# A change to a kernel

A Trainium2 kernel in raw Bass. Each change is traced through the code before it is run; then its result is given, and at the end why.

## The inputs

From the reference program:

~~~python
D_MODEL = 2048
BATCH = 1
SEQ = 256
DEPTH = 1
MEM_LEN = 256
ROPE_THETA = 500000.0
EPS = 1e-6
Q_BLOCK = 128
NEG = -1e30
NSA_HEADS = 16
NSA_KV_HEADS = 4
NSA_HPG = NSA_HEADS // NSA_KV_HEADS
NSA_DK = 96
NSA_DV = 64
NSA_ROT = NSA_DK // 4
CMP_BLOCK = 32
CMP_STRIDE = 16
SEL_BLOCK = 64
SEL_TOPK = 16
WINDOW = 512
MLA_HEADS = 16
MLA_NOPE = 64
MLA_ROPE = 32
MLA_DV = 64
MLA_Q_RANK = 512
MLA_KV_RANK = 256
XA_HEADS = 4
XA_DIM = 128
D_FF = 4 * D_MODEL
SPLITS = (NSA_HEADS * NSA_DK,
          NSA_KV_HEADS * NSA_DK, NSA_KV_HEADS * NSA_DV,
          NSA_KV_HEADS * NSA_DK, NSA_KV_HEADS * NSA_DV,
          NSA_KV_HEADS * NSA_DK, NSA_KV_HEADS * NSA_DV,
          NSA_HEADS * 3,
          MLA_Q_RANK, MLA_KV_RANK, MLA_ROPE,
          D_MODEL, D_MODEL)
D_IN = (NSA_HEADS * NSA_DK + 3 * NSA_KV_HEADS * (NSA_DK + NSA_DV) + NSA_HEADS * 3
        + MLA_Q_RANK + MLA_KV_RANK + MLA_ROPE + 2 * D_MODEL)
PLE_DIM = 256
HEAD_DIM = 128
ATTN_HEADS = 8
def setup_inputs(seed=0):
    out = dict(first_inputs(seed))
    for name, value in second_inputs(seed + 1).items():
        if name != "x":
            out[name + "_2"] = value
    return out
def setup_inputs(seed=0):
    import zlib
    import numpy as np
    out = dict(_drawn_inputs(seed))
    spreads = {}
    factors = {'g_mix': 7.244,
     'cmp_pos_k': 8.0,
     'cmp_pos_v': 8.0,
     'mla_g_q': 8.0,
     'mla_g_kv': 8.0,
     'g_xattn': 8.0,
     'g_mem': 8.0,
     'g_mlp': 2.667,
     'q_norm_2': 8.0,
     'k_norm_2': 8.0,
     'g_ret_2': 3.051,
     'g_ple_2': 22.522,
     'b_ple_gate_2': 200.0}
    for name, (base, spread) in spreads.items():
        noise = np.random.default_rng([zlib.crc32(name.encode()), seed]).standard_normal(out[name].shape)
        drawn = base * np.exp(spread * noise) if base else spread * noise
        out[name] = __import__('jax').numpy.asarray(drawn.astype(out[name].dtype))
    for name, factor in factors.items():
        out[name] = (out[name] * factor).astype(out[name].dtype)
    return out
~~~

## The kernel

This version passes the check below. Parts that the changes do not touch are left out, as marked.

~~~python
from contextlib import ExitStack
import numpy as np
import concourse.bass as bass
from concourse import mybir
F32 = mybir.dt.float32
F32R = mybir.dt.float32r
BF16 = mybir.dt.bfloat16
ALU = mybir.AluOpType
ACT = mybir.ActivationFunctionType
AX = mybir.AxisListType
ds = bass.ds
P = 128
SEQ = 256
TT = SEQ // P
D = 2048
KT = D // P
COLS = 512
GKT = 4
# ... lines 19 to 23 left out
HEADS, KVH, DK, DV = 16, 4, 96, 64
HPG = HEADS // KVH
# ... lines 26 to 34 left out
QR, KVR, ROPE = 512, 256, 32
O_CKV = O_CQ + QR
O_KR = O_CKV + KVR
QKV = O_KR + ROPE
O_GA, O_GB = QKV, QKV + D
ROTA = DK // 4
NOPE = 64
CB, CS = 32, 16
NC = (SEQ - CB) // CS + 1
# ... lines 44 to 50 left out
CAUSAL = 3 * P
CONST = {}
# ... lines 53 to 82 left out
    seen = (np.arange(NC) * CS + CB - 1)[None, None, :] <= (
        np.arange(TT)[None, :, None] * P + np.arange(P)[:, None, None])
# ... lines 85 to 88 left out
    for name, (at, n) in CONST.items():
# ... lines 90 to 94 left out
    for tq, tk in ((0, 0), (1, 0), (1, 1)):
# ... lines 96 to 101 left out
    for name, (at, n) in CONST2.items():
# ... lines 103 to 109 left out
    def loop(self, n, body, first=0):
        for i in range(n):
            body(first + i)
def plan_items():
    items = []
    def add(kind, **what):
# ... lines 116 to 118 left out
        items.append(dict(kind=kind, n=n, p=p, u=u, **what))
        return n
    groups = [("nsa", g) for g in range(KVH)] + [("mla", g) for g in range(HEADS // 4)]
    def preps(i):
        if i >= len(groups):
            return []
        kind, g = groups[i]
        return [("q", kind, g, i % 2), ("k", kind, g, i % 2)]
    for what, kind, g, slot in preps(0):
        last = add("prep", what=what, fam=kind, g=g, slot=slot)
    for i, (kind, g) in enumerate(groups):
        nxt, need = preps(i + 1), last + 1
# ... lines 131 to 137 left out
        for j, (pair, br) in enumerate(todo):
# ... lines 139 to 146 left out
VHEAD = {"nsa": DV, "mla": DV}
BLOCKS = {f: ((0, 0), (1, 0), (1, 1)) for f in ("nsa", "mla")}
BLOCKS2 = BLOCKS["mla"]
KC_AT, KS_AT, KW_AT = 1, 16, 16 + SEQ
def score_cols(it, t):
    if it["fam"] == "nsa" and it["br"] == 1:
        return ((16, 16 + P), (32 + P, 32 + 3 * P))[t]
    bs = [b for b, (tq, _) in enumerate(BLOCKS[it["fam"]]) if tq == t]
    return bs[0] * P, (bs[-1] + 1) * P
def build(nc, a, out):
    items, calls = plan_items()
    total = 469
    ctx = ExitStack()
    with ctx:
        base = -(-nc.sbuf_base // 64) * 64
        KB = 1024
        def sb(name, shape, dtype, at):
            assert at % 4 == 0
            return nc.alloc_sbuf_tensor_at(name, shape, dtype, offset=base + at)
# ... lines 166 to 168 left out
        A_AT, B_AT, H_AT, W_AT = 64 * KB, 96 * KB, 128 * KB, 144 * KB
        ahi = sb("ahi", [P, KT, SEQ], F32R, A_AT)
        alo = sb("alo", [P, KT, SEQ], F32R, A_AT + 16 * KB)
        bhi = sb("bhi", [P, KT, SEQ], F32R, B_AT)
        blo = sb("blo", [P, KT, SEQ], F32R, B_AT + 16 * KB)
        h = sb("h", [P, TT, D], F32, H_AT)
        qkv = sb("qkv", [P, TT, QKV], F32, W_AT)
        P_AT = W_AT + 34464
        prob = sb("prob", [P, 2, 2, CAUSAL], F32, P_AT)
        probT = sb("probT", [P, 2, 2, CAUSAL], F32, P_AT + 6 * KB)
        qm = sb("qm", [P, TT, HEADS * DK], F32, P_AT + 12 * KB)
        C_AT = P_AT + 24 * KB
        chi = sb("chi", [P, 6, SEQ], F32R, H_AT)
# ... lines 182 to 190 stand in the diff
        k1T = sb("k1T", [DK, KVH, SEQ], F32, B_AT + 20 * KB)
        k2T = sb("k2T", [DK, KVH, SEQ], F32, B_AT + 24 * KB)
        w1v = sb("w1v", [DV, CB, DV], F32, P_AT + 12 * KB)
        w2k = sb("w2k", [DK, DK], F32, P_AT)
        w2v = sb("w2v", [DV, DV], F32, P_AT + 512)
# ... lines 196 to 231 left out
        def sc(name, shape, dtype=F32, parts=P):
            n = int(np.prod(shape)) * (2 if dtype == BF16 else 4)
            at = C_AT + small[0]
# ... lines 235 to 246 left out
        gsig = sc("gsig", [TT, HEADS, 3])
        kccT = sc("kccT", [NB4], parts=DK)
        negmax = sc("negmax", [2, 4])
# ... lines 250 to 261 stand in the diff
        junk = sc("junk", [COLS], BF16)
        qss = sc("qss", [2, TT * H2])
        qrs = sc("qrs", [3, TT * H2])
        def const(name):
            at, n = CONST[name]
            return con[:, at:at + n]
        def const2(name):
            at, n = CONST2[name]
            return con2[:, at:at + n]
        ident = const("ident")
        acc = [ctx.enter_context(nc.psum_tensor(f"acc{s}", [P, 2 * COLS], F32)) for s in range(2)]
        tb = [ctx.enter_context(nc.psum_tensor(f"tb{s}", [P, 2 * COLS], F32)) for s in range(2)]
        def sem(name):
            return ctx.enter_context(nc.semaphore(name))
        x_in = [sem(f"x_in{n}") for n in range(4)]
        first_in = [sem(f"first_in{k}") for k in range(GKT - 1)]
        warm, first_turn, first_whi, first_wlo, first_ahi, first_lo = map(sem, ("warm", "first_turn", "first_whi", "first_wlo", "first_ahi", "first_lo"))
        half_done, half_logit, half_sig, half_ready = map(sem, (
            "half_done", "half_logit", "half_sig", "half_ready"))
        const_in, gmix_in, gains_in, cmpw_in, h_in, mem_in = map(sem, (
            "const_in", "gmix_in", "gains_in", "cmpw_in", "h_in", "mem_in"))
        gfin_in, con2_in, ple_in, out_done, setup = map(sem, (
            "gfin_in", "con2_in", "ple_in", "out_done", "setup"))
        raw_in = [sem(f"raw_in{s}") for s in range(RAW)]
        w_hi, w_lo, mm_done = sem("w_hi"), sem("w_lo"), sem("mm_done")
        acc_free = [sem(f"acc_free{s}") for s in range(2)]
        turn_ready, turn_hi, turned = sem("turn_ready"), sem("turn_hi"), sem("turned")
        small_ready = sem("small_ready")
        ssq_done, var_ready, rstd_ready = sem("ssq_done"), sem("var_ready"), sem("rstd_ready")
        h_ready = sem("h_ready")
        hid_ready = sem("hid_ready")
        a_link, v_link = sem("a_link"), sem("v_link")
        cmp_t, cmp_pos, cmp_h, cmp_in, cmp_th, cmp_g, cmp_o, cmp_end = map(sem, (
            "cmp_t", "cmp_pos", "cmp_h", "cmp_in", "cmp_th", "cmp_g", "cmp_o", "cmp_end"))
        mla_ready, gsig_ready = sem("mla_ready"), sem("gsig_ready")
        front, prep_done, exp_done = sem("front"), sem("prep_done"), sem("exp_done")
        cmp_mask, cmp_sub, cmp_exp = sem("cmp_mask"), sem("cmp_sub"), sem("cmp_exp")
        cmp_p, cmp_pt, cmp_pts, cmp_pv, cmp_done = map(sem, (
# ... lines 300 to 305 stand in the diff
        fill_free, gate_b0 = sem("fill_free"), sem("gate_b0")
        mm_half, w_hi_half = sem("mm_half"), sem("w_hi_half")
        xa_front, xa_prep, xa_max, xa_exp, xa_pt, xa_pts, xa_ptv, xa_v, xa_pv, xa_o = map(sem, (
            "xa_front", "xa_prep", "xa_max", "xa_exp", "xa_pt", "xa_pts", "xa_ptv", "xa_v", "xa_pv", "xa_o"))
        mo_turn, mo_heads, mo_front, mo_max, mo_exp, mo_pt, mo_pts, mo_ptv, mo_pv, mo_o = map(sem, (
            "mo_turn", "mo_heads", "mo_front", "mo_max", "mo_exp", "mo_pt", "mo_pts", "mo_ptv", "mo_pv", "mo_o"))
        re_turn, re_heads, re_front, re_dec, re_pv, re_o = map(sem, (
# ... lines 313 to 334 left out
        G_FILL, G_XV, FILL_KT, FILL_COLS = 43, 111, 8, 256
        FILL_UNITS = 2 * KT
        ga0 = qkv[:, :, O_CQ:O_CQ + COLS]
        gb0 = qkv[:, :, O_KC:O_KC + COLS]
# ... lines 339 to 350 stand in the diff
                for _ in range(FILL[m]):
                    seen += 1
                    if seen % FILL_KT == 0:
                        at[m] = seen // FILL_KT
            return at
        FILL_ENDS = fill_ends()
        def fronts(m):
            return sum(it["kind"] != "cmp" for it in items[:m + 1])
        DEPTH = 3
# ... lines 360 to 373 left out
        def v2(ap):
            return ap.rearrange("p (t n) -> p t n", t=2)
        @block.sync
        def _(sp):
# ... lines 378 to 415 left out
            def gates(i):
                at, at_a, at_b = i * COLS - COLS, i * COLS + (O_GA - COLS), i * COLS + (O_GB - COLS)
# ... lines 418 to 470 left out
        def _(pool):
            with nc.allow_non_contiguous_dma(reason="small rows"):
# ... lines 473 to 479 left out
                pool.dma_start(prow[:, 0:DK], a["cmp_pos_k"]).then_inc(gains_in, 16)
                pool.dma_start(prow[:, DK:DK + DV], a["cmp_pos_v"]).then_inc(gains_in, 16)
                pool.wait_ge(mm_done, 12)
                pool.dma_start(w1k[:, :, :], a["cmp_w1_k"].rearrange("(j d) n -> d j n", d=DK)).then_inc(cmpw_in, 16)
                pool.dma_start(w1v[:, :, :], a["cmp_w1_v"].rearrange("(j d) n -> d j n", d=DV)).then_inc(cmpw_in, 16)
                pool.dma_start(w2k[:, :], a["cmp_w2_k"]).then_inc(cmpw_in, 16)
# ... lines 486 to 492 stand in the diff
                               ).then_inc(gfin_in, 16)
                pool.wait_ge(mm_done, 247)
                pool.dma_start(con2[:, :], a["const2"]).then_inc(con2_in, 16)
                for n, g in enumerate(("q_norm_2", "k_norm_2")):
                    pool.dma_start(qkg[:, n, :], a[g].rearrange("(a n) -> a n", a=1).to_broadcast([P, D2])
# ... lines 498 to 503 left out
        def _(pe):
            w = Walk()
            def turn(srcs, wait=None, into=None):
                if wait:
                    wait()
                if w.n["turn"] >= 2:
                    pe.wait_ge(turned, w.val("turn", -1))
                for n, src in enumerate(srcs):
                    last = nc.tensor.transpose((into or tb[w.n["turn"] % 2])[:, n * P:(n + 1) * P], src, ident)
                last.then_inc(turn_ready, 1)
                w.n["turn"] += 1
            def pieces(src, c0, n=GKT):
                return [src[:, t, c0 + k * P:c0 + (k + 1) * P] for k in range(n) for t in range(TT)]
# ... lines 517 to 534 left out
            def chunk(hi, lo, kts=KT, kt0=0, cols=COLS, hook=None, need=(), groups=None, head=None):
                groups = groups or max(1, kts // GKT)
                gk = kts // groups
                fresh()
                hooks = hook if isinstance(hook, dict) else {groups // 2: hook} if hook else {}
                for j in range(groups):
                    if j in hooks:
                        hooks[j]()
                    if j in need:
                        pe.wait_ge(turned, w.val("turn", -need[j] if isinstance(need, dict) else 0))
                    pe.wait_ge(w_hi, w.val("group", 1))
                    products(w.n["chunk"], 0, cols, *(head if head and j == 0 else (hi, lo)),
                             [kt0 + j * gk + k for k in range(gk)], w.n["group"] % SPLIT, 0, cols, j == 0, j == groups - 1,
                             between=lambda: pe.wait_ge(w_lo, w.val("group", 1))).then_inc(mm_done, 1)
                    w.n["group"] += 1
                w.n["chunk"] += 1
            AHEAD = {0: 2, 1: 1, 2: 1, 3: 0}
# ... lines 552 to 666 left out
            def value_of(it, hd, t):
                f, g = it["fam"], it["g"]
                if f == "nsa":
                    o = (O_VS if it["br"] == 1 else O_VW) + g * DV
                    return qkv[:, t, o:o + DV]
                return vm[:, t, hd * DV:(hd + 1) * DV]
            filled = [0]
            def fill(n):
                for u in range(filled[0], filled[0] + n):
                    if u == KT:
                        pe.wait_ge(fill_free, 1)
                    unit(u, G_FILL, tb[1][:, COLS:2 * COLS], ahi, alo)
                filled[0] += n
            def unit(u, g0, into, act_hi, act_lo):
# ... lines 681 to 685 left out
                for t in range(TT):
                    o = into[:, t * FILL_COLS:(t + 1) * FILL_COLS]
                    hi, lo = (x[:, kt, t * P:(t + 1) * P] for x in (act_hi, act_lo))
                    nc.tensor.matmul(o, hi, whi[:, g % SPLIT, wc], start=kt == 0 and t == 0, stop=False,
                                     skip_group_check=True)
                    nc.tensor.matmul(o, hi, wlo[:, g % SPLIT, wc], start=False, stop=False, skip_group_check=True)
                    last = nc.tensor.matmul(o, lo, whi[:, g % SPLIT, wc], start=False, stop=kt == KT - 1,
                                            skip_group_check=True)
# ... lines 694 to 696 left out
            def attend(ready):
                ms = list(calls[0])
# ... lines 699 to 701 left out
                def front_of(m):
# ... lines 703 to 718 left out
                    else:
                        pe.wait_ge(prep_done, it["need"])
# ... lines 721 to 723 left out
                        for n in range(2):
# ... lines 725 to 729 left out
                            for t in range(TT):
                                at, end = score_cols(it, t)
                                nk = end - at
                                if it["br"] == 1:
                                    at, nk = at - NC, nk + NC
# ... lines 735 to 739 left out
                    last.then_inc(front, 1)
                def middle_of(m):
# ... lines 742 to 748 stand in the diff
                        if items[m - 1]["kind"] == "cmp":
                            pe.wait_ge(cmp_pts, items[m - 1]["n"] + 1)
                        for n in range(2):
                            for b in range(len(BLOCKS[it["fam"]])):
# ... lines 753 to 755 left out
                    elif it["kind"] == "cmp":
                        pe.wait_ge(cmp_p, it["n"] + 1)
                        pe.wait_ge(pts_done, it["p"])
                        pe.wait_ge(ptv_done, it["p"])
                        for t in range(TT):
                            last = nc.tensor.transpose(tb[0][:, t * COLS + CAUSAL:(t + 1) * COLS],
                                                       pc[:, t, :, :].rearrange("p h c -> p (h c)"), ident)
                        last.then_inc(cmp_pt, 1)
                def end_of(m):
# ... lines 765 to 793 stand in the diff
                    if m <= ms[-1]:
                        front_of(m)
                    if ms[0] <= m - deep:
                        end_of(m - deep)
                    if ms[0] <= m - deep + 1 <= ms[-1]:
                        middle_of(m - deep + 1)
# ... lines 800 to 807 stand in the diff
                    if c is not None:
                        taken_by(pe, c)
                    if extra:
                        pe.wait_ge(*extra)
                turn(pieces(src, n * COLS), wait)
            def gates(i, last=False):
                mixed_turn = lambda n: (lambda: turn_chunk(mixed, n, C_MIX + 4 * n + 1)) if last else None
                chunk(ahi, alo)
# ... lines 816 to 828 stand in the diff
            chunk(mhi, mlo, hook=lambda: (turn_chunk(memt, 0, extra=(mem_in, 16)), turn_chunk(memt, 1)))
            chunk(mhi, mlo, hook=lambda: (turn_chunk(memt, 2), turn_chunk(memt, 3)))
            chunk(mhi, mlo, hook=lambda: (turn_chunk(h, 0, C_OUT), turn_chunk(h, 1, C_OUT + 1)))
            chunk(bhi, blo, hook=lambda: (turn_chunk(h, 2, C_OUT + 2), turn_chunk(h, 3, C_OUT + 3)), need=(0,))
            def x_heads(src, into):
# ... lines 834 to 837 left out
            def x_scores(pair, into):
                for n in range(2):
                    hd = 2 * pair + n
# ... lines 841 to 852 left out
            def x_values(pair, into):
# ... lines 854 to 856 left out
                for n in range(2):
                    hd = 2 * pair + n
# ... lines 859 to 874 left out
            def x_turn_out(pair):
                turn(pieces(ox, 2 * pair * P, 2), lambda: pe.wait_ge(xa_o, pair + 1),
                     into=tb[1][:, pair * COLS:(pair + 1) * COLS])
# ... lines 878 to 1075 left out
        def _(act):
# ... lines 1077 to 1088 left out
            def block_of(n, hook=None, ev=None, early=False):
                def out():
                    act.wait_ge(mm_done, w.val("used", n))
                    ev()
                hooks = hook if isinstance(hook, dict) else {n // 2: hook} if hook else {}
                for j in range(n + 1):
                    if j in hooks:
                        hooks[j]()
                    if early and j == n - 1:
                        out()
                    if j < n:
                        conv(1)
                if ev and not early:
                    out()
                w.n["used"] += n
                w.n["chunk"] += 1
# ... lines 1105 to 1114 left out
            def turn(hi, kt0, n=GKT, g=None, src=None):
                act.wait_ge(turn_ready, w.val("turn", 1))
                src = src or tb[w.n["turn"] % 2]
                if g is None:
                    last = nc.scalar.activation(hi[:, kt0:kt0 + n, :].rearrange("p k n -> p (k n)"),
                                                src[:, 0:n * SEQ], ACT.Copy)
                else:
                    for k in range(n):
                        last = nc.scalar.activation(hi[:, kt0 + k, :], src[:, k * SEQ:(k + 1) * SEQ], ACT.Copy,
                                                    scale=g[:, k:k + 1])
                last.then_inc(turn_hi, 1)
                w.n["turn"] += 1
# ... lines 1127 to 1192 left out
            block_of(4, {1: lambda: (turn(chi, 0, 4, gT2[:, 0:4]), latent_squares(O_CQ, QR, R_CQ, 7)),
                         2: lambda: (turn(chi, 4, 2, gT2[:, 4:6]), latent_squares(O_CKV, KVR, R_CKV, 8)),
                         3: lambda: (root(R_CQ), root(R_CKV))},
                     ev=lambda: take(lambda t: ga0[:, t, :], ACT.Sigmoid, R_X))
# ... lines 1197 to 1210 left out
            def fill_out(half):
                act.wait_ge(mm_done, G_FILL + 2 * half + 2)
# ... lines 1213 to 1216 left out
                last.then_inc(fill_free, 1)
            def conv_half(half):
# ... lines 1219 to 1222 left out
                nc.scalar.activation(whi[:, g % SPLIT, part], raw[:, g % RAW, part], ACT.Copy
                                     ).then_inc(w_hi if half else w_hi_half, 1)
                w.n["group"] += half
            def fill_step(m):
                if m - 1 in FILL_ENDS:
                    if FILL_ENDS[m - 1] == 2:
                        fill_out(0)
# ... lines 1230 to 1239 stand in the diff
                        nc.scalar.activation(probT[:, p % 2, 0, :], tb[0][:, 0:len(BLOCKS[f]) * P],
                                             ACT.Copy).then_inc(pts_done, 1)
                    if m not in calls[0]:
# ... lines 1243 to 1246 left out
                    if it["kind"] == "prep":
# ... lines 1248 to 1258 left out
                        nc.scalar.activation((qT if it["what"] == "q" else kT)[0:d, it["slot"], k0:k0 + n],
                                             s[0:d, 0:n], ACT.Copy, scale=scale).then_inc(prep_done, 1)
                    elif it["kind"] == "cmp":
                        act.wait_ge(cmp_sub, it["n"] + 1)
                        nc.scalar.activation(pc_s[:, :, :, :], pc_s[:, :, :, :], ACT.Exp).then_inc(cmp_exp, 1)
                    elif it["kind"] == "attn":
                        act.wait_ge(max_done, it["n"] + 1)
                        p = it["p"]
                        for n in range(2):
                            for t in range(TT):
                                bs = [b for b, (tq, _) in enumerate(BLOCKS[f]) if tq == t]
                                at, end = bs[0] * P, (bs[-1] + 1) * P
                                c0, c1 = score_cols(it, t)
                                last = nc.scalar.activation(
                                    prob[:, p % 2, n, at:end], s[:, n * COLS + c0:n * COLS + c1], ACT.Exp,
# ... lines 1274 to 1279 stand in the diff
                mixed_turn = lambda n: (lambda: turn(mhi, 4 * n)) if last else None
# ... lines 1281 to 1295 stand in the diff
                turn(bhi, 4 * n, g=gain("g_mem")[:, 4 * n:4 * n + 4])
                squares(memt, R_MEM, n)
# ... lines 1298 to 1302 left out
            block_of(4, lambda: (xa_turn(2), xa_turn(3), root(R_XA)),
                     ev=lambda: take(lambda t: kvx[:, t, col(0)], r=R_MEM))
            def x_heads(n, dst, src, scale):
                act.wait_ge(xa_front, n)
                nc.scalar.activation(dst[:, 0, :], src[:, :], ACT.Copy, scale=scale).then_inc(xa_prep, 1)
# ... lines 1308 to 1316 left out
            def x_probs(pair, s):
                act.wait_ge(xa_pt, pair + 1)
                nc.scalar.activation(probTx[:, pair, 0, :], s[:, 0:COLS], ACT.Copy).then_inc(xa_pts, 1)
# ... lines 1320 to 1327 left out
            block_of(4, {3: lambda: x_heads(1, kTx, tb[0], 1.0)},
                     ev=lambda: take(lambda t: qx[:, t, :], r=R_XA), early=True)
# ... lines 1330 to 1451 left out
        def _(dve):
            w = Walk()
            V = nc.vector
            def link(ins):
                ins.then_inc(v_link, 1)
                w.n["link"] += 1
            def linked():
                dve.wait_ge(v_link, w.val("link"))
# ... lines 1460 to 1469 left out
            def block_of(n, hook=None, ev=None, early=False):
                def out():
                    dve.wait_ge(mm_done, w.val("used", n))
                    c = w.n["chunk"]
                    ev(acc[c % 2], acc_free[c % 2])
                hooks = hook if isinstance(hook, dict) else {n // 2: hook} if hook else {}
                for j in range(n + 1):
                    if j in hooks:
                        hooks[j]()
                    if early and j == n - 1:
                        out()
                    if j < n:
                        conv(1)
                if ev and not early:
                    out()
                w.n["used"] += n
                w.n["chunk"] += 1
            def turn(hi, lo, kt0, n=GKT, g=None, src=None):
                dve.wait_ge(turn_hi, w.val("turn", 1))
                src = src or tb[w.n["turn"] % 2]
                if g is None:
                    flat = lambda x: x[:, kt0:kt0 + n, :].rearrange("p k n -> p (k n)")
                    last = V.tensor_tensor(flat(lo), src[:, 0:n * SEQ], flat(hi).bitcast(F32), ALU.subtract)
                else:
                    for k in range(n):
                        last = V.scalar_tensor_tensor(lo[:, kt0 + k, :], src[:, k * SEQ:(k + 1) * SEQ],
                                                      g[:, k:k + 1], hi[:, kt0 + k, :].bitcast(F32),
                                                      ALU.mult, ALU.subtract)
                last.then_inc(turned, 1)
                w.n["turn"] += 1
# ... lines 1500 to 1568 left out
            half = ROTA // 2
# ... lines 1570 to 1631 left out
            def query_latent_rope(t):
# ... lines 1633 to 1635 left out
                c_, s_ = (cs[n][:, t:t + 1, :].to_broadcast([P, HEADS, bh]) for n in ("cosb", "sinb"))
                rope(qr[:, t, :, NOPE:NOPE + bh], qr[:, t, :, NOPE + bh:DK], c_, s_, scratch(rtmp2, HEADS, bh),
                     by=(mla_ready, t + 1))
            second_half(lambda t: kcat[:, t, 8:16, 0:NOPE], R_CKV, lambda s: s.rearrange("p (h d) -> p h d", d=NOPE))
# ... lines 1640 to 1649 stand in the diff
                if it["kind"] == "attn":
                    p, f = it["p"], it["fam"]
                    dve.wait_ge(front, fronts(m))
                    b4 = const("cadd").rearrange("p (t c) -> p t c", t=TT).unsqueeze(1).to_broadcast([P, 2, TT, NC])
# ... lines 1654 to 1666 left out
                elif it["kind"] == "cmp":
# ... lines 1668 to 1671 left out
                    linked()
                    V.tensor_tensor(fl(pc_s[:, :, :, :]), fl(pc_s[:, :, :, :]), wide(csum[:, 0, :]), ALU.subtract
                                    ).then_inc(cmp_sub, 1)
            def probs_of(m):
# ... lines 1676 to 1682 stand in the diff
                if it["kind"] == "attn":
                    dve.wait_ge(pt_done, it["n"] + 1)
                    V.tensor_copy(probT[:, p % 2, 1, :], tb[0][:, COLS:COLS + len(BLOCKS[f]) * P]).then_inc(ptv_done, 1)
# ... lines 1686 to 1741 stand in the diff
                    dve.wait_ge(w_hi, w.val("group", 1))
                else:
                    dve.wait_ge(w_hi_half, n)
                ins = V.tensor_tensor(wlo[:, g % SPLIT, part], raw[:, g % RAW, part],
# ... lines 1746 to 1748 left out
                w.n["group"] += half
            def attend():
                ms = calls[0]
                deep = DEPTH
# ... lines 1753 to 1759 stand in the diff
                        probs_of(m)
                    if m - 1 in FILL_ENDS:
# ... lines 1762 to 1767 stand in the diff
                block_of(4)
                mixed_turn = lambda n: (lambda: turn(mhi, mlo, 4 * n)) if last else None
                block_of(2, mixed_turn(0), ev=lambda s, done: (
                    dve.wait_ge(acc_free[(w.n["chunk"] - 1) % 2], w.val("chunk", -1, 2) + 1),
                    V.tensor_tensor(out_(), v2(s[:, :]), sga[:, :, :], ALU.mult).then_inc(done, 1)))
                block_of(4, mixed_turn(1))
                def second(s, done):
                    c = w.n["chunk"]
                    dve.wait_ge(acc_free[(c - 1) % 2], w.val("chunk", -1, 2) + 1)
                    dve.wait_ge(acc_free[c % 2], w.val("chunk", -2, 2) + 1)
                    link(V.tensor_tensor(sgb[:, :, :], v2(s[:, :]), sgb[:, :, :], ALU.mult))
# ... lines 1779 to 1788 stand in the diff
            def first_second(s, done):
                taken_by(dve, C_MIX)
                dve.wait_ge(gate_b0, 1)
# ... lines 1792 to 1799 stand in the diff
                turn(hi, lo, 4 * n, g=gain(g)[:, 4 * n:4 * n + 4])
            dve.wait_ge(h_in, 16)
            mem_turn = lambda n: gturn(bhi, blo, "g_mem", n)
# ... lines 1803 to 2013 left out
            def gud(pairs=4, first=False, last=False):
                for n in range(pairs):
                    def gate(s, done):
                        dve.wait_ge(gate_sig, w.val("gate", 1))
                        for t in range(TT):
                            ins = V.scalar_tensor_tensor(gsl[:, t, :], s[:, t * COLS:(t + 1) * COLS],
# ... lines 2020 to 2022 left out
                    def up(s, done):
                        dve.wait_ge(acc_free[(w.n["chunk"] - 1) % 2], w.val("chunk", -1, 2) + 1)
                        for t in range(TT):
                            ins = V.scalar_tensor_tensor(hid1[n % 2][:, t, :], s[:, t * COLS:(t + 1) * COLS],
# ... lines 2027 to 2106 left out
~~~

## The check

Each version is built for the chip and then run in the instruction-level simulator with its race detector on. The run must end, and the outputs must be finite and agree with the reference within bounds. A version can fail by a data race, a semaphore race, a deadlock, NaN or inf, wrong values, a read of memory that it has not written, or a refusal by the build. The simulator fills memory that was never written with NaN and refuses most reads of bytes that still belong to an earlier tile.

## Change 1, to the kernel above

~~~diff
--- before.py
+++ after.py
@@ -182,9 +182,9 @@
         clo = sb("clo", [P, 6, SEQ], F32R, H_AT + 6 * KB)
         qT = sb("qT", [P, 2, 4 * SEQ], F32, H_AT)
         kT = sb("kT", [P, 2, 4 * SEQ], F32, H_AT + 8 * KB)
-        kcat = sb("kcat", [P, TT, HEADS, DK], F32, B_AT)
-        vm = sb("vm", [P, TT, HEADS * DV], F32, B_AT + 12 * KB)
-        bdv = sb("bdv", [P, KVH, HPG * DV], F32, B_AT + 28 * KB)
+        kcat = sb("kcat", [P, TT, HEADS, DK], F32, B_AT + 16 * KB)
+        vm = sb("vm", [P, TT, HEADS * DV], F32, B_AT + 8 * KB)
+        bdv = sb("bdv", [P, KVH, HPG * DV], F32, B_AT)
         w1k = sb("w1k", [DK, CB, DK], F32, B_AT)
         v1T = sb("v1T", [DV, KVH, SEQ], F32, B_AT + 12 * KB)
         v2T = sb("v2T", [DV, KVH, SEQ], F32, B_AT + 16 * KB)
@@ -250,12 +250,11 @@
         sums = sc("sums", [4, 4])
         rinv = sc("rinv", [2, 4])
         csum = sc("csum", [4, 8])
-        o_tmp = nc.alloc_sbuf_tensor_at("o_tmp", [P, 2, TT, DV], F32, offset=base + B_AT + 20 * KB)
         rtmp = nc.alloc_sbuf_tensor_at("rtmp", [P, 4, TT * HEADS * ROPE // 2], F32, offset=base + P_AT + 4 * KB)
-        rtmp2 = nc.alloc_sbuf_tensor_at("rtmp2", [P, 4, HEADS * ROPE // 2], F32, offset=base + B_AT + 24 * KB)
-        pc_s = nc.alloc_sbuf_tensor_at("pc_s", [P, TT, HPG, NC], F32, offset=base + B_AT + 21 * KB)
-        pc = nc.alloc_sbuf_tensor_at("pc", [P, TT, HPG, 32], F32, offset=base + B_AT + 22 * KB)
-        pcT = nc.alloc_sbuf_tensor_at("pcT", [P, TT, P], F32, offset=base + B_AT + 23 * KB)
+        rtmp2 = nc.alloc_sbuf_tensor_at("rtmp2", [P, 4, HEADS * ROPE // 2], F32, offset=base + B_AT + 28 * KB)
+        pc_s = nc.alloc_sbuf_tensor_at("pc_s", [P, TT, HPG, NC], F32, offset=base + B_AT + 4 * KB)
+        pc = nc.alloc_sbuf_tensor_at("pc", [P, TT, HPG, 32], F32, offset=base + B_AT + 5 * KB)
+        pcT = nc.alloc_sbuf_tensor_at("pcT", [P, TT, P], F32, offset=base + B_AT + 6 * KB)
         grows = nc.alloc_sbuf_tensor_at("grows", [P, P], F32, offset=base + P_AT + 4 * KB)
         grows2 = nc.alloc_sbuf_tensor_at("grows2", [32, P], F32, offset=base + P_AT + 4608)
         prow = nc.alloc_sbuf_tensor_at("prow", [CB, DK + DV], F32, offset=base + P_AT + 5 * KB)
@@ -300,6 +299,7 @@
             "cmp_p", "cmp_pt", "cmp_pts", "cmp_pv", "cmp_done"))
         max_done, pt_done, pv_done, o_done = map(sem, ("max_done", "pt_done", "pv_done", "o_done"))
         pts_done, ptv_done = sem("pts_done"), sem("ptv_done")
+        scaled, o_hi, o_lo = sem("scaled"), sem("o_hi"), sem("o_lo")
         qk_var, qk_rstd, qk_ready, r_var, r_rstd, r_ready = map(sem, (
             "qk_var", "qk_rstd", "qk_ready", "r_var", "r_rstd", "r_ready"))
         gate_sig, out_ready, z_rstd = sem("gate_sig"), sem("out_ready"), sem("z_rstd")
@@ -339,12 +339,20 @@
         def fill_plan():
             plan = {m: 1 for m in calls[0] if m < 2 or items[m]["kind"] != "prep"}
             last = calls[0][-1]
-            for m in (last - 15, last - 16, last - 10, last - 6, last - 4, last - 2):
+            for m in (last - 15, last - 16, last - 10, last - 6):
                 del plan[m]
             plan.update({2: 2, 4: 2, last + 1: 1, last + 2: 1})
-            assert sum(plan.values()) == FILL_UNITS - 2
+            assert sum(plan.values()) == FILL_UNITS
             return plan
         FILL = fill_plan()
+        def group_of(it):
+            return it["g"] + (0 if it["fam"] == "nsa" else KVH)
+        def group_start(m):
+            it = items[m]
+            return it["kind"] == "attn" and it["pair"] == 0 and it["br"] in (0, 1)
+        def group_end(m):
+            it = items[m]
+            return it["kind"] == "attn" and it["pair"] == 1 and it["br"] in (0, 2)
         def fill_ends():
             at, seen = {}, 0
             for m in sorted(FILL):
@@ -486,7 +494,7 @@
                 pool.dma_start(w2v[:, :], a["cmp_w2_v"]).then_inc(cmpw_in, 16)
                 pool.wait_ge(pv_done, items[calls[0][-1]]["u"] + 1)
                 pool.dma_start(h[:, :, :], tok(a["x"])).then_inc(h_in, 16)
-                pool.wait_ge(turned, 14)
+                pool.wait_ge(turned, 10)
                 pool.dma_start(memt[:, :, :], tok(a["mem"])).then_inc(mem_in, 16)
                 pool.wait_ge(xa_pv, 2)
                 pool.dma_start(gfin[:, :], a["g_final"].rearrange("(a n) -> a n", a=1).to_broadcast([P, D])
@@ -742,7 +750,7 @@
                     it = items[m]
                     if it["kind"] == "attn":
                         p = it["p"]
-                        pe.wait_ge(exp_done, it["n"] + 1)
+                        pe.wait_ge(scaled, it["n"] + 1)
                         if it["n"] >= 1:
                             pe.wait_ge(pts_done, it["n"])
                             pe.wait_ge(ptv_done, p)
@@ -765,29 +773,29 @@
                     it = items[m]
                     if it["kind"] == "prep":
                         return
-                    u = it["u"]
-                    if u:
-                        pe.wait_ge(o_done, u)
+                    pairs_at = lambda n: tb[1][:, n * SEQ:(n + 1) * SEQ]
                     if it["kind"] == "cmp":
                         pe.wait_ge(cmp_pts, it["n"] + 1)
-                        for t in range(TT):
-                            last = nc.tensor.matmul(tb[1][:, t * HPG * DV:(t + 1) * HPG * DV],
-                                                    pcT[:, t, :], bdv[:, it["g"], :], start=True, stop=True)
+                        for pair in range(2):
+                            last = nc.tensor.matmul(pairs_at(pair), bdv[:, it["g"], pair * P:(pair + 1) * P],
+                                                    pcT[:, :, :].rearrange("p t i -> p (t i)"),
+                                                    start=False, stop=False, skip_group_check=True)
                         last.then_inc(pv_done, 1)
                     else:
                         f, p = it["fam"], it["p"]
-                        dv = VHEAD[f]
+                        first = group_start(m)
+                        if first and group_of(it):
+                            pe.wait_ge(o_done, group_of(it))
                         pe.wait_ge(ptv_done, p + 1)
                         pe.wait_ge(pts_done, it["n"] + 1)
-                        for n in range(2):
-                            hd = 4 * it["g"] + 2 * it["pair"] + n
-                            for t in range(TT):
-                                bs = [b for b, (tq, _) in enumerate(BLOCKS[f]) if tq == t]
-                                o = tb[1][:, (n * TT + t) * dv:(n * TT + t + 1) * dv]
-                                for b in bs:
-                                    last = nc.tensor.matmul(o, probT[:, p % 2, n, b * P:(b + 1) * P],
-                                                            value_of(it, hd, BLOCKS[f][b][1]),
-                                                            start=b == bs[0], stop=b == bs[-1])
+                        o = pairs_at(it["pair"])
+                        for tk in range(TT):
+                            for n in range(2):
+                                hd = 4 * it["g"] + 2 * it["pair"] + n
+                                last = nc.tensor.matmul(o[n * DV:(n + 1) * DV, tk * P:SEQ], value_of(it, hd, tk),
+                                                        probT[:, p % 2, n, 2 * tk * P:(2 + tk) * P],
+                                                        start=first and tk == 0, stop=it["br"] != 1 and tk == 1,
+                                                        skip_group_check=True)
                         last.then_inc(pv_done, 1)
                 deep = DEPTH
                 for m in range(ms[0], ms[-1] + 1 + deep):
@@ -800,8 +808,6 @@
                     fill(FILL.get(m, 0))
                 for m in ms[-2:]:
                     pe.wait_ge(*released(m))
-            def attended():
-                pe.wait_ge(o_done, items[-1]["u"] + 1)
             attend({("nsa", "q"): (cmp_in, 2), ("mla", "q"): (mla_ready, 2)})
             def turn_chunk(src, n, c=None, extra=None):
                 def wait():
@@ -816,13 +822,10 @@
                 chunk(bhi, blo, 8, hook=mixed_turn(0))
                 chunk(ahi, alo, hook=mixed_turn(1))
                 chunk(bhi, blo, 8, kt0=8, hook=mixed_turn(2))
-            turn(pieces(qkv, 0))
-            fill(2)
-            turn(pieces(qkv, 4 * P), into=acc[0])
-            chunk(bhi, blo, 8, need={0: 1, 1: 1},
-                  hook={1: lambda: (attended(), turn(pieces(qm, 0)))})
-            chunk(bhi, blo, 8, kt0=8, need={0: 1, 1: 0},
-                  hook={0: lambda: turn(pieces(qm, 4 * P), lambda: pe.wait_ge(fill_free, 2))})
+            for half in range(2):
+                chunk(bhi, blo, 8, kt0=8 * half,
+                      hook={j: lambda n=2 * half + j: pe.wait_ge(o_lo, n + 1) for j in range(2)})
+            pe.wait_ge(fill_free, 2)
             w.loop(2, gates)
             gates(3, last=True)
             chunk(mhi, mlo, hook=lambda: turn_chunk(mixed, 3, C_MIX + 13), need=AHEAD)
@@ -1230,10 +1233,28 @@
                     conv_half(0)
                 if m - 2 in FILL_ENDS:
                     conv_half(1)
+            def o_out(m):
+                it = items[m]
+                n = group_of(it)
+                act.wait_ge(pv_done, it["u"] + 1)
+                for t in range(TT):
+                    src = tb[1][:, 0:COLS].rearrange("p (k t i) -> p k t i", k=2, t=TT)[:, :, t, :]
+                    dst = (qkv if it["fam"] == "nsa" else qm)[:, t, 2 * it["g"] * P:2 * (it["g"] + 1) * P]
+                    last = nc.scalar.activation(dst.rearrange("p (k i) -> p k i", i=P), src, ACT.Copy)
+                last.then_inc(o_done, 1)
+            def o_rounded(n):
+                act.wait_ge(o_done, 2 * (n + 1))
+                for t in range(TT):
+                    src = (qkv if n < 2 else qm)[:, t, n % 2 * COLS:(n % 2 + 1) * COLS]
+                    last = nc.scalar.activation(bhi[:, 4 * n:4 * n + 4, t * P:(t + 1) * P],
+                                                src.rearrange("p (k i) -> p k i", i=P), ACT.Copy)
+                last.then_inc(o_hi, 1)
             def attend():
                 back = DEPTH - 1
                 for m in range(calls[0][0], calls[0][-1] + 1 + back):
                     fill_step(m)
+                    if m - DEPTH in calls[0] and group_end(m - DEPTH):
+                        o_out(m - DEPTH)
                     if m - back in calls[0] and items[m - back]["kind"] == "attn":
                         f, p = items[m - back]["fam"], items[m - back]["p"]
                         act.wait_ge(pt_done, items[m - back]["n"] + 1)
@@ -1274,6 +1295,8 @@
                                     bias=negmax[:, p % 2, n * TT + t:n * TT + t + 1],
                                     accum_out=sums[:, p % 4, n * TT + t:n * TT + t + 1])
                         last.then_inc(exp_done, 1)
+                    if m in (calls[0][-1] - 1, calls[0][-1]):
+                        o_rounded(m - calls[0][-1] + 1)
             attend()
             def gates(i, last=False):
                 block_of(4, None, lambda: take(lambda t: sga[:, t, :], ACT.Sigmoid, R_X))
@@ -1281,15 +1304,16 @@
                 block_of(2, mixed_turn(0))
                 block_of(4, mixed_turn(1), lambda: take(lambda t: sgb[:, t, :], ACT.Sigmoid, R_X))
                 block_of(2, mixed_turn(2))
-            turn(bhi, 0)
+            o_out(calls[0][-1])
             conv(1)
             w.n["used"] += 4
+            o_rounded(2)
+            o_rounded(3)
             fill_out(1)
-            turn(bhi, 4, src=acc[0])
             def second_gate():
                 nc.scalar.activation(gb0, gb0, ACT.Sigmoid).then_inc(gate_b0, 1)
-            block_of(2, {1: lambda: turn(bhi, 8)})
-            block_of(2, {0: lambda: turn(bhi, 12), 1: second_gate})
+            block_of(2)
+            block_of(2, {1: second_gate})
             w.loop(2, gates)
             gates(3, last=True)
             def mem_turn(n):
@@ -1640,10 +1664,6 @@
             query_latent_rope(0)
             second_half(lambda t: vm[:, t, col(1)], R_CKV)
             query_latent_rope(1)
-            def o_view(it):
-                hd = 4 * it["g"] + 2 * it["pair"]
-                src = qkv if it["fam"] == "nsa" else qm
-                return src[:, :, 0:HEADS * DV].rearrange("p t (h d) -> p h t d", d=DV)[:, hd:hd + 2]
             def front_of(m):
                 it = items[m]
                 s = acc[bank(m)]
@@ -1676,7 +1696,45 @@
                 it = items[m]
                 b4 = const("cmul").rearrange("p (t c) -> p t c", t=TT).unsqueeze(2).to_broadcast([P, TT, HPG, NC])
                 dve.wait_ge(cmp_exp, it["n"] + 1)
-                V.tensor_tensor(pc[:, :, :, 0:NC], pc_s[:, :, :, :], b4, ALU.mult).then_inc(cmp_p, 1)
+                flat = pc[:, :, :, 0:NC].rearrange("p t h c -> p (t h) c")
+                link(V.tensor_tensor(pc[:, :, :, 0:NC], pc_s[:, :, :, :], b4, ALU.mult))
+                linked()
+                link(V.tensor_reduce(csum[:, 1, :], flat, AX.X, ALU.add))
+                linked()
+                link(V.tensor_scalar(csum[:, 1, :], csum[:, 1, :], 1e-30, None, ALU.max))
+                linked()
+                link(V.reciprocal(csum[:, 2, :], csum[:, 1, :]))
+                linked()
+                link(V.tensor_tensor(csum[:, 3, :].rearrange("p (t h) -> p t h", t=TT),
+                                     csum[:, 2, :].rearrange("p (t h) -> p t h", t=TT),
+                                     gsig[:, :, HPG * it["g"]:HPG * (it["g"] + 1), 0], ALU.mult))
+                linked()
+                V.tensor_tensor(flat, flat, csum[:, 3, :].unsqueeze(2).to_broadcast([P, TT * HPG, NC]), ALU.mult
+                                ).then_inc(cmp_p, 1)
+            def scale_of(m):
+                it = items[m]
+                if it["kind"] != "attn":
+                    return
+                p = it["p"]
+                dve.wait_ge(exp_done, it["n"] + 1)
+                if it["n"]:
+                    dve.wait_ge(scaled, it["n"])
+                linked()
+                link(V.reciprocal(rinv[:, 0, :], sums[:, p % 4, :]))
+                linked()
+                r = rinv[:, 0, :].rearrange("p (n t) -> p n t", t=TT)
+                if it["fam"] == "nsa":
+                    if it["n"] == 0:
+                        dve.wait_ge(gsig_ready, 1)
+                    hd = 4 * it["g"] + 2 * it["pair"]
+                    link(V.tensor_tensor(rinv[:, 1, :].rearrange("p (n t) -> p n t", t=TT), r,
+                                         gsig[:, :, hd:hd + 2, it["br"]].rearrange("p t h -> p h t"), ALU.mult))
+                    linked()
+                    r = rinv[:, 1, :].rearrange("p (n t) -> p n t", t=TT)
+                for t in range(TT):
+                    x = prob[:, p % 2, :, t * P:(2 * t + 1) * P]
+                    last = V.tensor_tensor(x, x, r[:, :, t:t + 1].to_broadcast([P, 2, (t + 1) * P]), ALU.mult)
+                last.then_inc(scaled, 1)
             def middle_of(m):
                 it = items[m]
                 f, p, u = it.get("fam"), it["p"], it["u"]
@@ -1686,56 +1744,14 @@
                 elif it["kind"] == "cmp":
                     dve.wait_ge(cmp_pt, it["n"] + 1)
                     V.tensor_copy(pcT[:, :, :], v2(tb[0][:, :])[:, :, CAUSAL:COLS]).then_inc(cmp_pts, 1)
-            def end_of(m):
-                it = items[m]
-                if it["kind"] == "cmp":
-                    dve.wait_ge(cmp_p, it["n"] + 1)
-                    link(V.tensor_reduce(csum[:, 1, :], pc[:, :, :, 0:NC].rearrange("p t h c -> p (t h) c"),
-                                         AX.X, ALU.add))
-                    linked()
-                    link(V.tensor_scalar(csum[:, 1, :], csum[:, 1, :], 1e-30, None, ALU.max))
-                    linked()
-                    link(V.reciprocal(csum[:, 2, :], csum[:, 1, :]))
-                    linked()
-                    if it["n"] == 0:
-                        dve.wait_ge(gsig_ready, 1)
-                    link(V.tensor_tensor(csum[:, 3, :].rearrange("p (t h) -> p t h", t=TT),
-                                         csum[:, 2, :].rearrange("p (t h) -> p t h", t=TT),
-                                         gsig[:, :, HPG * it["g"]:HPG * (it["g"] + 1), 0], ALU.mult))
-                    dve.wait_ge(pv_done, it["u"] + 1)
-                    dve.wait_ge(o_done, it["u"])
-                    linked()
-                    g = it["g"]
-                    o = qkv[:, :, g * HPG * DV:(g + 1) * HPG * DV]
-                    src = tb[1][:, 0:TT * HPG * DV]
-                    each = src.rearrange("p (h d) -> p h d", d=DV)
-                    link(V.tensor_tensor(each, each, csum[:, 3, :].unsqueeze(2).to_broadcast([P, TT * HPG, DV]), ALU.mult))
-                    linked()
-                    V.tensor_tensor(o, o, v2(src), ALU.add).then_inc(o_done, 1)
-                elif it["kind"] == "attn":
-                    f, u = it["fam"], it["u"]
-                    dv = VHEAD[f]
-                    dve.wait_ge(pv_done, u + 1)
-                    src = tb[1][:, 0:4 * dv].rearrange("p (n t d) -> p n t d", n=2, t=TT)
-                    linked()
-                    if u:
-                        dve.wait_ge(o_done, u)
-                    link(V.reciprocal(rinv[:, 0, :], sums[:, it["p"] % 4, :]))
-                    linked()
-                    r = rinv[:, 0, :].rearrange("p (n t) -> p n t", t=TT)
-                    if f == "nsa":
-                        hd = 4 * it["g"] + 2 * it["pair"]
-                        link(V.tensor_tensor(rinv[:, 1, :].rearrange("p (n t) -> p n t", t=TT), r,
-                                             gsig[:, :, hd:hd + 2, it["br"]].rearrange("p t h -> p h t"), ALU.mult))
-                        linked()
-                        r = rinv[:, 1, :].rearrange("p (n t) -> p n t", t=TT)
-                    k = r.unsqueeze(3).to_broadcast([P, 2, TT, dv])
-                    if f == "nsa" and it["br"] == 2:
-                        link(V.tensor_tensor(o_tmp[:, :, :, :], src, k, ALU.mult))
-                        linked()
-                        V.tensor_tensor(o_view(it), o_view(it), o_tmp[:, :, :, :], ALU.add).then_inc(o_done, 1)
-                    else:
-                        V.tensor_tensor(o_view(it), src, k, ALU.mult).then_inc(o_done, 1)
+            def o_rest(n):
+                dve.wait_ge(o_hi, n + 1)
+                for t in range(TT):
+                    src = (qkv if n < 2 else qm)[:, t, n % 2 * COLS:(n % 2 + 1) * COLS]
+                    at = (slice(None), slice(4 * n, 4 * n + 4), slice(t * P, (t + 1) * P))
+                    last = V.tensor_tensor(blo[at], src.rearrange("p (k i) -> p k i", i=P), bhi[at].bitcast(F32),
+                                           ALU.subtract)
+                last.then_inc(o_lo, 1)
             def conv_half(half, n):
                 g, part = w.n["group"], slice(half * GSIZE // 2, (half + 1) * GSIZE // 2)
                 if half:
@@ -1753,7 +1769,7 @@
                 for m in range(ms[0], ms[-1] + 1 + deep):
                     if m <= ms[-1]:
                         front_of(m)
-                    for step, k in ((end_of, m - deep), (middle_of, m - deep + 1)):
+                    for step, k in ((scale_of, m - 1), (middle_of, m - deep + 1)):
                         if k in ms:
                             step(k)
                     if m in ms and items[m]["kind"] == "cmp":
@@ -1762,6 +1778,8 @@
                         conv_half(0, FILL_ENDS[m - 1])
                     if m - 2 in FILL_ENDS:
                         conv_half(1, FILL_ENDS[m - 2])
+                    if m in (ms[-1], ms[-1] + 1):
+                        o_rest(m - ms[-1])
             attend()
             def gates(i, last=False):
                 out_ = lambda: mixed[:, :, col(i) if isinstance(i, int) else ds(i * COLS, COLS)]
@@ -1779,10 +1797,10 @@
                     linked()
                     V.tensor_tensor(out_(), out_(), sgb[:, :, :], ALU.add).then_inc(done, 1)
                 block_of(2, mixed_turn(2), ev=second)
-            turn(bhi, blo, 0)
             conv(1)
             w.n["used"] += 4
-            turn(bhi, blo, 4, src=acc[0])
+            o_rest(2)
+            o_rest(3)
             def first_mixed(s, done):
                 taken_by(dve, C_GA0)
                 V.tensor_tensor(mixed[:, :, col(0)], v2(s[:, :]), ga0, ALU.mult).then_inc(done, 1)
@@ -1792,8 +1810,8 @@
                 link(V.tensor_tensor(gb0, v2(s[:, :]), gb0, ALU.mult))
                 linked()
                 V.tensor_tensor(mixed[:, :, col(0)], mixed[:, :, col(0)], gb0, ALU.add).then_inc(done, 1)
-            block_of(2, {1: lambda: turn(bhi, blo, 8)}, ev=first_mixed)
-            block_of(2, {0: lambda: turn(bhi, blo, 12)}, ev=first_second)
+            block_of(2, ev=first_mixed)
+            block_of(2, ev=first_second)
             w.loop(2, lambda i: gates(i + 1))
             gates(3, last=True)
             def gturn(hi, lo, g, n):
~~~

### Trace

1. Hunks in order.
 - SBUF map: `kcat` to B+16K, `vm` to B+8K, `bdv` to B+0, `rtmp2` to B+28K, `pc_s`/`pc`/`pcT` to B+4K/5K/6K; `o_tmp` dropped.
 - Semaphores `scaled`, `o_hi`, `o_lo` added.
 - `fill_plan` deletes four keys instead of six and asserts 32; `group_of`, `group_start`, `group_end` added.
 - Pool: the `memt` load waits `turned` 10 instead of 14.
 - PE: the middle waits `scaled`; the value products come out transposed, accumulated in `tb[1]` columns 0:512; `attended`, the four turns and the trailing `fill(2)` are removed; chunks wait `o_lo`.
 - ACT: `o_out` and `o_rounded` write `o_done`, `o_hi`, `bhi`.
 - DVE: the normalisation moves into `probs_of` and `scale_of`; `end_of` goes; `o_rest` writes `blo` and `o_lo`.

2. SBUF map, in bytes from B_AT. `bdv` is 4·4·64·4 = 4096, 0 to 4K. `pc_s` is 2·4·15·4 = 480 from 4K, `pc` 1024 from 5K, `pcT` 1024 from 6K to 7K. `vm` is 8192, 8K to 16K. `kcat` is 12288, 16K to 28K. `rtmp2` is 4096, 28K to 32K. These do not overlap one another. `w1k` holds 0 to 12K during compression, so `bdv` and `pc` now share its bytes. Is `bdv` written while `w1k` is still wanted? The writer of `bdv` is in left-out lines, so this stays open and carries no weight.

3. Early rounding into bytes still live? `o_rounded(0)` on ACT at m = last-1 writes `bhi` kt 0 to 3, bytes 0 to 4K, where `bdv` lay; `o_rounded(1)` writes 4K to 8K, where `pc_s`, `pc`, `pcT` lay. Both follow `act.wait_ge(o_done, 2)` and `4`, which are the ends of the NSA groups, reached after `pv_done` of those items. `o_rest(0)` and `(1)` write `blo` kt 0 to 7, bytes 16K to 24K, over `kcat`, whose last reader is the last key prep, several items earlier. `vm` at 8K to 16K is overwritten only by `o_rounded(2)` and `(3)`, after `o_out(calls[0][-1])` has waited for the last `pv_done`. That closes.

4. PSUM accumulation in `tb[1]` columns 0:512, one bank. At the first attention item of a group, pair 0, n = 0 writes partitions 0 to 63 and n = 1 partitions 64 to 127, each with start set at tk = 0. The Trainium skill's PSUM page states that such a start clears the bits of the whole bank on the quadrants written, so pair 1 at columns 256:512 finds clear bits and overwrites. tk = 0 uses probT columns 0:256 (blocks 0,0 and 1,0) into columns 0:256 of the pair; tk = 1 uses 256:384 into columns 128:256. The shapes agree: 64 value columns stationary, 256 or 128 moving. Between groups PE waits `o_done` at `group_of`, and ACT raises it in `o_out`. For group 1 the wait is 1, met by the end of group 0. Where `cmp` falls within the item order is left out.

5. `scale_of(m-1)` on DVE: it waits `exp_done` n+1, multiplies `prob` in place over t·128 to (2t+1)·128, that is 0:128 and 128:384, with 128 and 256 columns for t = 0 and 1; the shapes match. PE's transposes wait `scaled` n+1. `gsig_ready` is waited at n = 0 of the attention items; the compressed path in `probs_of` has no such wait of its own, and whether an earlier attention item precedes it depends on the hidden order.

6. The fill plan. The groups give 16 preps, 8 MLA attention items, and, with two branches and two pairs plus one `cmp` per NSA group, 20 NSA items: 44 items, last = 43. Non-prep items plus m = 0 and 1 make 30. Old: 30 - 6 = 24, plus keys 2 and 4 at two units each, plus last+1 and last+2, is 30 = 32 - 2, provided 2 and 4 are preps, which agrees with the passing assert. New: 30 - 4 + 4 + 2 = 32, so the new assert holds.

7. What do the ends become? `fill_ends` walks `sorted(FILL)` and sets `at[m] = seen // FILL_KT` at every eighth unit. Old `seen` stopped at 30, so ends were 1, 2, 3 and the fourth group ended in the removed `fill(2)`, outside the loop. New `seen` reaches 32 on the largest key, last+2 = 45, which has one unit. So `FILL_ENDS[45] = 4` is a new entry. Who acts on it?

8. ACT: `for m in range(calls[0][0], calls[0][-1] + 1 + back)` with `back = DEPTH - 1` = 2, so m ends at 45. `fill_step(45)` tests `m - 1` = 44 and `m - 2` = 43. The entry at 45 is never seen, and ACT runs `conv_half(0)` for ends 1, 2, 3 only. Each raises `w_hi_half` by one through `.then_inc(w_hi if half else w_hi_half, 1)`, leaving it at 3. ACT then handles the next group with a whole `conv(1)`.

9. DVE: `for m in range(ms[0], ms[-1] + 1 + deep)` with `deep = DEPTH` = 3, so m ends at 46. At m = 46, `if m - 1 in FILL_ENDS:` is true, and `conv_half(0, FILL_ENDS[45])` is issued with n = 4. With half = 0 the branch is `dve.wait_ge(w_hi_half, n)`, a wait for 4. In the first trips the pairing is right: end 1 waits for 1, end 3 for 3. The fourth has no partner in ACT's loop.

10. Could a later increment meet it? `conv`'s own lines are left out, but the passing numbering ties `w_hi_half` to the fill-end count, so a plain `conv` raising it would spoil the waits for 1 to 3. Any later ACT half conversion would come far on, and none is printed. Before that, the first chunk after attention has PE at `pe.wait_ge(o_lo, n + 1)`. n = 0 and 1 are raised by `o_rest` at m = 43 and 44, but n = 2 needs `o_rest(2)`, which follows the blocked DVE wait. PE also needs `w_lo` for that first group, which DVE's `conv(1)` writes after the same wait. PE therefore stops, `mm_done` stops, and ACT stops in its next `mm_done` wait. The wait for 4 is not met.

11. Remaining places. `fill_out(1)` waits `mm_done` of the fourth fill group, which PE finishes at m = 45; PE's `fill_free` 2 follows from it. The `turned` change from 14 to 10 matches four removed turns. These close.

12. Weighing: steps 2, 4 and 5 leave hidden-line doubts only. Step 9 holds on every schedule: DVE issues one half conversion more than ACT and waits for a `w_hi_half` value that the printed ACT code stops short of. The forecast is that the run hangs at the end of the attention phase, with DVE at `w_hi_half` ≥ 4, PE at `w_lo` or `o_lo`, and ACT behind PE.

Verdict before the run: it deadlocks (chance of passing: 10 in 100).

### Result

The version deadlocked.

~~~text
DeadlockException: Deadlock detected!
simulate(): machine quiescent with 29 timeline(s) still parked — deadlock:
  core 0 I-1121: parked on SemWait { wait: SyncWait { sync_type: semaphore, id: 137, ant_name: Some("turned"), wait_mode: sem_ge_imm, wait_value: Some(10), wait_reg: None }, receive_overhead_ns: 8 }
  core 0 I-16154: parked on SemWait { wait: SyncWait { sync_type: semaphore, id: 128, ant_name: Some("raw_in0"), wait_mode: sem_ge_imm, wait_value: Some(416), wait_reg: None }, receive_overhead_ns: 4 }
  core 0 I-18736: parked on SemWait { wait: SyncWait { sync_type: semaphore, id: 188, ant_name: Some("w_hi_half"), wait_mode: sem_ge_imm, wait_value: Some(4), wait_reg: None }, receive_overhead_ns: 7 }
  core 0 I-248: parked on SemWait { wait: SyncWait { sync_type: semaphore, id: 131, ant_name: Some("w_lo"), wait_mode: sem_ge_imm, wait_value: Some(49), wait_reg: None }, receive_overhead_ns: 0 }
[cut]
~~~

## Trying a fix

Step 9 found this fault: I-18736 is DVE's `w_hi_half` wait for 4, and I-16154 and `turned` 10 are not PE's waits. PE is parked at `w_lo` 49. DVE must skip the partnerless half. The removed turns also likely ordered `fill_out(1)` before `second_gate`; a `fill_free` wait restores that.

~~~diff
--- before.py
+++ after.py
@@ -1312,4 +1312,5 @@
             fill_out(1)
             def second_gate():
+                act.wait_ge(fill_free, 2)
                 nc.scalar.activation(gb0, gb0, ACT.Sigmoid).then_inc(gate_b0, 1)
             block_of(2)
@@ -1775,5 +1776,5 @@
                     if m in ms and items[m]["kind"] == "cmp":
                         probs_of(m)
-                    if m - 1 in FILL_ENDS:
+                    if m - 1 in FILL_ENDS and m < ms[-1] + deep:
                         conv_half(0, FILL_ENDS[m - 1])
                     if m - 2 in FILL_ENDS:
~~~

With `m < ms[-1] + deep`, DVE drops only the half conversion at m = 46, and both engines convert that group whole by `conv(1)`, as before the change. The halves for ends 1 to 3 stay. The `fill_free` wait cannot block, because ACT issues `fill_out(1)` earlier and PE finishes its fill at m = 45. The remaining risk is a race that the hang hid, in the moved buffers or in the transposed value sums. Chance of passing: 77 in 100.

The patched version passed the check.

The pass confirms that the unpaired half conversion was the fault, and the guard cures it; the patched version was not run on a chip. The guard adds no wait. The `fill_free` wait rests on a guess at left-out lines of `fill_out`, and no run tested it alone, so it may be more order than needed. Bounding the entries that `fill_ends` records would likely mend the same fault in the shared table (some lines that may read the table are left out).

## Why change 1 failed

The rule comes from the code: both engines must act on the same ends, since each half conversion on DVE waits for one increment by ACT.

What protected these lines before was the count alone. The same test and the same loop lengths stand in the first kernel, but its plan stopped at 30 units, so the ends were 1, 2 and 3, and DVE's extra trip found no entry. By the code a chip would also wait for ever on the missing increment (not run).

The trace in hindsight. The forecast was right, by the real cause. Steps 7 to 9 decided it, and their counts (32 units, end 4 at m = 45, loops to 45 and 46) recount correctly.

Step 3 gives too weak a reason for `o_rounded(0)`: `o_done` 2 marks the end of the second NSA group only, while `bdv` is read up to the last `cmp` item. The finding stands, because ACT has by then passed `o_out` of the last NSA group, whose `pv_done` wait covers that item.

Step 10 says "PE also needs `w_lo` for that first group". Likely false: `mm_done` is 47 after the fill, so the first group would wait for 48, and the parked 49 fits the second (`val` is left out).

Step 10's "ACT stops in its next `mm_done` wait" is likely false too: the next `block_of(2)` has no `ev`, and the parked `raw_in0` 416 fits ACT's `conv`. The same holds for "ACT behind PE" in step 12.

Step 2's doubt over `bdv` and step 5's over `gsig_ready` rested on left-out lines. The patched version keeps both, so the simulator accepts them; for the chip they remain open.

To carry over. When a schedule table shared by several engines gains an entry at its last key, check each engine's loop bound against the offset at which it looks that key up, and count the increments and waits each engine then issues.
